# A change to a kernel

A Trainium2 kernel in raw Bass. Each change is traced through the code before it is run; then its result is given, and at the end why.

## The inputs

From the reference program:

~~~python
D_MODEL = 1024
BATCH = 1
SEQ = 1024
DEPTH = 2
GRID_W = 64
CTX_LEN = 256
HEAD_DIM = 64
ROPE_THETA = 10000.0
EPS = 1e-6
ATTN_SCALE = HEAD_DIM ** -0.5
Q_BLOCK = 128
ATT_WIDTH = D_MODEL // 2
ATT_HEADS = ATT_WIDTH // HEAD_DIM
ATT_KV_HEADS = ATT_HEADS // 4
ATT_GROUP = ATT_HEADS // ATT_KV_HEADS
ATT_KV_WIDTH = ATT_KV_HEADS * HEAD_DIM
POOL_WINDOWS = (2, 4, 8, 16)
POOL_WIDTH = D_MODEL // 4
POOL_GROUP_DIM = POOL_WIDTH // len(POOL_WINDOWS)
NA_WIDTH = D_MODEL // 4
NA_HEADS = NA_WIDTH // HEAD_DIM
NA_KH_MAX = 8
NA_KW = 16
MIX_WIDTH = ATT_WIDTH + POOL_WIDTH + NA_WIDTH
IN_SPLITS = (ATT_WIDTH, ATT_KV_WIDTH, ATT_KV_WIDTH, ATT_WIDTH,
             POOL_WIDTH, POOL_WIDTH,
             NA_WIDTH, NA_WIDTH, NA_WIDTH, NA_WIDTH)
IN_OFFSETS = tuple(int(o) for o in np.cumsum((0,) + IN_SPLITS))
IN_WIDTH = IN_OFFSETS[-1]
SPLIT_POINTS = IN_OFFSETS[1:-1]
DEPTH_2 = 1
CHUNK = 64
PLE_DIM = 256
FOX_HEADS = 8
FOX_HEAD_DIM = 64
RWKV_HEADS = 8
DECAY_LORA = 64
def setup_inputs(seed=0):
    out = dict(first_inputs(seed))
    for name, value in second_inputs(seed + 1).items():
        if name != "x":
            out[name + "_2"] = value
    return out
def setup_inputs(seed=0):
    import zlib
    import numpy as np
    out = dict(_drawn_inputs(seed))
    spreads = {}
    factors = {'att_q_gain': 8.0,
     'att_k_gain': 8.0,
     'pool_scale': 3.705,
     'na_q_gain': 8.0,
     'na_k_gain': 8.0,
     'na_rpb': 8.0,
     'k_k_2': 3.84,
     'gn_g_2': 4.255,
     'gn_b_2': 22.029,
     'g_ple_2': 200.0,
     'g_ffn_2': 3.304,
     'conv_b_2': 3.218,
     'p_2': 8.0,
     'w_ple_gate_2': 8.0,
     'w_ple_up_2': 8.0}
    for name, (base, spread) in spreads.items():
        noise = np.random.default_rng([zlib.crc32(name.encode()), seed]).standard_normal(out[name].shape)
        drawn = base * np.exp(spread * noise) if base else spread * noise
        out[name] = __import__('jax').numpy.asarray(drawn.astype(out[name].dtype))
    for name, factor in factors.items():
        out[name] = (out[name] * factor).astype(out[name].dtype)
    return out
~~~

## The kernel

This version passes the check below. Parts that the changes do not touch are left out, as marked.

~~~python
from contextlib import ExitStack
import concourse.bass as bass
import numpy as np
from concourse import mybir
ACT = mybir.ActivationFunctionType
ALU = mybir.AluOpType
AX_X = mybir.AxisListType.X
F32 = mybir.dt.float32
F32R = mybir.dt.float32r
P = 128
D = 1024
KD = D // P
SEQ = 1024
CTX = 256
TOK = SEQ + CTX
HD = 64
GRID_W = 64
ROWS = SEQ // GRID_W
DEPTH = 2
BANK = 512
# ... lines 21 to 25 left out
NA_HEADS = 4
NA_SLOTS = 16
RPB_ROW = 2 * GRID_W - 1
CHUNK = 64
# ... lines 30 to 32 left out
FOX_TILES = 4
C_LOW = 32
R_TILES = 4
R_ALL = 3 * R_TILES + 2
R_HEADS = 2 * R_TILES
N_CHUNKS = SEQ // CHUNK
LEVELS = 6
GN_EPS = 64e-5
DECAY_RATE = float(np.exp(-0.5))
def constants():
    ident = np.eye(P, dtype=np.float32)
# ... lines 44 to 50 left out
    half = 16
    freq = (np.float32(10000.0) ** (-np.arange(half, dtype=np.float32) / np.float32(half))).astype(np.float32)
    t = np.arange(SEQ)
    pos = np.where((np.arange(P) % 64 < 32)[:, None], (t // GRID_W)[None], (t % GRID_W)[None]).astype(np.float32)
    ang = (pos * freq[np.arange(P) % 16][:, None]).astype(np.float32)
    inv = np.zeros((P, 2, TOK), np.float32)
    for tile in range(2):
        for h in range(2):
            w = 2 ** (2 * tile + h + 1)
            for base, n in ((0, SEQ), (SEQ, CTX)):
                i = np.arange(n)
                cnt = np.minimum(i + w // 2 - 1, n - 1) - np.maximum(i - w // 2, 0) + 1
                inv[h * 64:(h + 1) * 64, tile, base:base + n] = (1.0 / cnt)[None]
    c = np.arange(GRID_W)
    c0 = np.clip(c - 8, 0, GRID_W - 16)
# ... lines 66 to 81 stand in the diff
        minus_row[part:part + heads] = np.kron(-np.eye(heads), np.ones((1, P)))
    pick = np.zeros((P, NORM_TILES, 2 * NORM_TILES), np.float32)
    spread = np.zeros((2 * NORM_TILES, NORM_TILES, P), np.float32)
    for tile in range(NORM_TILES):
        for h in range(2):
            pick[h * HD:(h + 1) * HD, tile, 2 * tile + h] = 1.0 / HD
            spread[2 * tile + h, tile, h * HD:(h + 1) * HD] = 1.0
    running = np.ones((P, SEQ), np.float32)
    running[:, ::CHUNK] = 0.0
    return {
        "c_minus_row": minus_row, "c_running": running, "c_pick": pick, "c_spread": spread,
# ... lines 93 to 99 stand in the diff
        self.eng, self.sem, self.n = eng, sem, 0
    def done(self, ins):
        self.n = self.n + 1
        ins.then_inc(self.sem, 1)
        self.eng.wait_ge(self.sem, self.n)
class Program:
    def __init__(self, nc, ins, out, stack):
        self.nc, self.ins, self.out, self.stack = nc, ins, out, stack
        self.acc = stack.enter_context(nc.psum_tensor("acc", [P, 2, 3 * BANK], F32))
        self.aux = stack.enter_context(nc.psum_tensor("aux", [P, 2, BANK], F32))
        self.names = 0
        self.semaphores = []
    def sbuf(self, st, name, shape, dtype=F32, side="left"):
        self.names += 1
        return st.enter_context(self.nc.sbuf_tensor(f"{name}_{self.names}", shape, dtype, side=side))
    def pair(self, st, name, shape, side="left"):
        return (self.sbuf(st, name + "_hi", shape, F32R, side), self.sbuf(st, name + "_lo", shape, F32R, side))
    def sem(self, name):
        self.names += 1
        self.semaphores.append(self.nc.alloc_semaphore(f"{name}_{self.names}"))
        return self.semaphores[-1]
# ... lines 121 to 126 left out
def load(pg, pairs):
    loaded = pg.sem("operands_loaded")
    with pg.nc.Block() as block:
        @block.sync
        def _(sp):
            for dst, src in pairs:
                sp.dma_start(dst, src).then_inc(loaded, 16)
            sp.wait_ge(loaded, 16 * len(pairs))
# ... lines 135 to 141 left out
        self.loaded = [pg.sem("weights_loaded") for _ in range(2)]
        self.rounded, self.parted = pg.sem("weights_rounded"), pg.sem("weights_parted")
        self.first_rounded = pg.sem("first_weights_rounded")
        self.half = nk // 2
        self.half_loaded, self.half_parted = pg.sem("half_loaded"), pg.sem("half_parted")
def stream_weights(sp, tile_of, w, n):
    first = tile_of(0, 0)
    sp.dma_start(w.raw[:, 0, :w.half], first[:, :w.half]).then_inc(w.half_loaded, 16)
    sp.dma_start(w.raw[:, 0, w.half:], first[:, w.half:]).then_inc(w.loaded[0], 16)
# ... lines 151 to 162 left out
    for j, (b, ks, loaded, parted) in enumerate(pieces):
# ... lines 164 to 178 left out
def multiply(nc, pe, w, rhs, acc, chunks, nk, acc_ready, acc_free, n, turns=1):
    hi, lo = rhs
    def product(b, c0, cn, k):
        out, cols, kr = acc[:, b, c0:c0 + cn], slice(c0, c0 + cn), k + b * (turns - 1) * nk
# ... lines 183 to 192 left out
        for c0, cn in chunks:
# ... lines 194 to 207 left out
MAIN = [(0, BANK), (BANK, BANK)]
# ... lines 209 to 211 left out
def gemm_store(pg, w_of, n, rhs, z, chunks, nk=KD, func=None, loads=()):
# ... lines 213 to 216 left out
        acc_ready, acc_free, loaded = pg.sem("acc_ready"), pg.sem("acc_free"), pg.sem("operands_loaded")
# ... lines 218 to 242 left out
def gemm_gate(pg, w_of, n, rhs, y, y0, chunks, func=ACT.Silu):
# ... lines 244 to 277 left out
def gemm_residual(pg, w_of, n, rhs, x, parts, nk, store=None):
# ... lines 279 to 314 left out
def feature_norm(pg, cn, x, h, width, parts, x_dram=None, loads=()):
    nc = pg.nc
    chunks = [c for c in BOTH if c[0] < width]
    with ExitStack() as st:
        sq = pg.sbuf(st, "squares", [P, 2, width])
        total = pg.sbuf(st, "squares_sum", [P, width])
        n_tiles = width // P
# ... lines 322 to 331 left out
        operands = pg.sem("operands_loaded")
# ... lines 333 to 382 left out
                nc.vector.scalar_tensor_tensor(diag[:], cn["ident"][:].unsqueeze(1).to_broadcast([P, n_tiles, P]), float(D),
                                               rstd[:].unsqueeze(2).to_broadcast([P, n_tiles, P]), ALU.mult, ALU.mult).then_inc(diag_ready, 1)
# ... lines 385 to 416 left out
def part_tiles(pg, tiles, dst, loads=()):
# ... lines 418 to 420 left out
    loaded = pg.sem("operands_loaded")
# ... lines 422 to 439 left out
def head_norm(pg, cn, jobs, width, rope):
    nc, I = pg.nc, pg.ins
    chunks = [c for c in BOTH if c[0] < width]
    n = len(jobs)
    heads = 2 * n
    with ExitStack() as st:
# ... lines 446 to 449 left out
        if rope:
            turned, level = pg.sbuf(st, "turned", [P, SEQ]), pg.sbuf(st, "level", [P, SEQ])
        loaded, sq_ready, sq_used = pg.sem("operands_loaded"), pg.sem("squares_ready"), pg.sem("squares_used")
        rms_ready, inverted, spread_ready, normed = pg.sem("rms_ready"), pg.sem("inverted"), pg.sem("spread_ready"), pg.sem("normed")
        rot_ready, rot_used, level_ready, done = pg.sem("rot_ready"), pg.sem("rot_used"), pg.sem("level_ready"), pg.sem("done")
# ... lines 455 to 542 left out
                    mm = nc.tensor.transpose(pg.aux[:, g % 2, j * P:(j + 1) * P], tile, cn["ident"][:])
# ... lines 544 to 550 left out
    def __init__(self, q, maxima, blocks, v, k=None, keys=None, bias=None):
        self.q, self.k, self.keys, self.maxima, self.blocks, self.v, self.bias = q, k, keys, maxima, blocks, v, bias
def pair_attention(pg, cn, pairs, q_cols, totals, ring, beside=None, mask=None):
# ... lines 554 to 557 left out
    exps, blocks, first_exp = [], [], []
    for p, pair in enumerate(pairs):
        first_exp.append(len(exps))
        for q0, qn, tiles in pair.blocks:
# ... lines 562 to 575 left out
    at = 2 * len(exps)
    for b in reversed(range(len(blocks))):
        first, last, p, q0, qn = blocks[b]
        at = min(at - 1, 2 * first - 3)
# ... lines 580 to 588 left out
    order = [task for at in sorted(tasks) if at < 0 for task in tasks[at]]
# ... lines 590 to 623 left out
        inverse = pg.sbuf(st, "inverse", [P, BANK])
# ... lines 625 to 633 left out
        halves = (slice(0, HD), slice(HD, P))
# ... lines 635 to 865 left out
    for g, (u0, count, dst) in enumerate(groups):
# ... lines 867 to 874 left out
        sums = pg.sbuf(st, "sums", [P, 2])
        inv_sums = pg.sbuf(st, "inv_sums", [P, 2])
        turns, value = [pg.aux[:, 0, :]] + [pg.acc[:, b, 2 * BANK:] for b in range(2)], pg.aux[:, 1, :]
# ... lines 878 to 880 left out
        out_ready, out_copied, own = pg.sem("out_ready"), pg.sem("out_copied"), pg.sem("dve_step")
# ... lines 882 to 985 left out
        self.pg, self.cn, self.l, self.mod, self.gains = pg, cn, l, mod, (gain_x, gain_c)
# ... lines 987 to 991 left out
        self.rows = pg.sbuf(st, "rows", [2, self.n * P])
        self.bias = pg.sbuf(st, "bias", [P, self.n])
        self.gain = pg.sbuf(st, "gain", [P, KD])
        self.loaded = [pg.sem("weights_loaded") for _ in range(2)]
        self.small, self.acc_ready, self.copied = pg.sem("small_loaded"), pg.sem("acc_ready"), pg.sem("row_copied")
        self.cond_ready, self.turned, self.own = pg.sem("cond_ready"), pg.sem("turned"), pg.sem("dve_step")
# ... lines 998 to 1000 left out
        tiles = self.pg.ins["w_mod"][self.l, g * self.wide:(g + 1) * self.wide].rearrange("t p k n -> p t k n")
# ... lines 1002 to 1006 left out
        nc, I, l = self.pg.nc, self.pg.ins, self.l
# ... lines 1008 to 1032 left out
            mm = nc.tensor.transpose(self.pg.aux[:, 0, 2 * m:2 * m + 2], self.rows[:, m * P:(m + 1) * P], self.cn["ident"][0:2, 0:2])
# ... lines 1034 to 1036 left out
        step = Counter(dve, self.own)
# ... lines 1038 to 1064 left out
def pooling(pg, l, z, out, parts, modulation_in):
    nc, I = pg.nc, pg.ins
    width = TOK if len(parts) == 2 else SEQ
    chunks = BOTH if len(parts) == 2 else MAIN
    with ExitStack() as st:
        inv = pg.sbuf(st, "inv_count", [P, 2, TOK])
# ... lines 1071 to 1073 left out
        loaded, own, cleared = pg.sem("operands_loaded"), pg.sem("dve_step"), pg.sem("weights_cleared")
        pooled, mixed = pg.sem("pooled"), pg.sem("mixed")
        m = modulation_in(st)
        with nc.Block() as block:
# ... lines 1078 to 1095 left out
            def _(dve):
# ... lines 1097 to 1100 left out
                for s0, n in parts:
# ... lines 1102 to 1104 left out
                    for tile in range(2):
# ... lines 1106 to 1120 left out
                        done = nc.vector.tensor_tensor(z[:, tile, s0:s0 + n], mid, z[:, tile, s0:s0 + n], ALU.subtract)
# ... lines 1122 to 1141 left out
    nc, I = pg.nc, pg.ins
# ... lines 1143 to 1149 left out
        cleared, loaded, own = pg.sem("cleared"), pg.sem("masks_loaded"), pg.sem("dve_step")
# ... lines 1151 to 1194 left out
    nc, I = pg.nc, pg.ins
# ... lines 1196 to 1224 left out
def mixers(pg, cn, l, feats, st, next_modulation):
    nc, I = pg.nc, pg.ins
# ... lines 1227 to 1231 left out
    with ExitStack() as att:
        kv_heads, n_tiles = 2, TOK // P
# ... lines 1234 to 1248 left out
        by_head = lambda t: mix[:, t, 0:2 * BANK].rearrange("p (h n) -> p h n", h=2)
        def query_pair(p):
            kv = p // 2
            maxima = [[(c0, min(428, TOK - c0), []) for c0 in range(0, TOK, 428)] for qb in range(SEQ // P)] + [[(SEQ, CTX, [])] for qb in range(q_ctx)]
            blocks = [(q0, BANK, [(t, 0, False) for t in range(n_tiles)]) for q0, _ in MAIN]
# ... lines 1254 to 1257 left out
        pair_attention(pg, cn, [query_pair(p) for p in range(4)], SEQ + q_ctx * P, [by_head(5), total[:]], 4, by_head(4))
# ... lines 1259 to 1267 left out
    with ExitStack() as na:
# ... lines 1269 to 1280 left out
        inner = pg.sbuf(na, "bias_inner", [P, NA_HEADS, 10, GRID_W])
        na_bias(pg, l, table, inner)
        units, groups = [], []
        for h in range(NA_HEADS):
            lo, kt = h % 2 * HD, 2 + h // 2
            for qb in range(SEQ // P + q_ctx):
                q = z[lo:lo + HD, h // 2, qb * P:(qb + 1) * P]
                v_of = lambda t: v_tok[:, t, h * HD:(h + 1) * HD]
                k_of = lambda c0, cw: z[lo:lo + HD, kt, c0:c0 + cw]
# ... lines 1290 to 1477 left out
def forget_sums(pg, cn, h, c_parts, minus_c):
    nc, I = pg.nc, pg.ins
    n = FOX_TILES * 2
    with ExitStack() as st:
# ... lines 1482 to 1487 left out
        loaded, made, act_step, own = pg.sem("operands_loaded"), pg.sem("logits_made"), pg.sem("act_step"), pg.sem("dve_step")
# ... lines 1489 to 1504 left out
                    mm = nc.tensor.transpose(pg.aux[:, 0, t * n:(t + 1) * n], c_sum[:, t * P:(t + 1) * P], cn["ident"][0:n, 0:n])
# ... lines 1506 to 1535 left out
def forgetting_attention(pg, cn, h, yT):
    nc, I = pg.nc, pg.ins
    n_heads, n_tiles = FOX_TILES * 2, SEQ // P
    with ExitStack() as st:
# ... lines 1540 to 1552 left out
        with ExitStack() as prep:
            gains = pg.sbuf(prep, "gains", [P, 2])
            rows, masks = pg.sbuf(prep, "minus_row", [P, n_heads * P]), pg.sbuf(prep, "causal", [P, 2, P])
# ... lines 1556 to 1564 left out
        def forgetting_pair(p):
# ... lines 1566 to 1575 left out
            blocks = [(q0, BANK, [(t, max(0, t * P - q0), t * P >= q0) for t in range((q0 + BANK) // P)]) for q0, _ in MAIN]
            return Pair(q[:, p, :], maxima, blocks, lambda t, hh: v_tok[:, t, (2 * p + hh) * HD:(2 * p + hh + 1) * HD], k=k[:, p, :],
                        bias=lambda t, hh: minus_c[:, t, 2 * p + hh:2 * p + hh + 1])
        pair_attention(pg, cn, [forgetting_pair(p) for p in range(FOX_TILES)], SEQ,
                       [k[:, 0, :].rearrange("p (h n) -> p h n", h=2), total[:]], 3, mask=causal[:, 1, :])
def round_operands(pg, pairs):
    done = pg.sem("rounded")
# ... lines 1583 to 1588 left out
def rwkv_prepare(pg, cn, z, cols, a_in, b_in, bonus, end_decay):
    nc, I = pg.nc, pg.ins
    with ExitStack() as st:
        lora = pg.sbuf(st, "lora", [P, R_TILES * P])
        running = pg.sbuf(st, "running", [P, SEQ])
        total, before, inv, cur, prev, kk, sq, rk = (
            pg.sbuf(st, k, [P, SEQ]) for k in ("total", "before", "inv_decay", "decay", "prev_decay", "kk", "sq", "r_k"))
        sigs, rates = pg.sbuf(st, "sig", [P, 2, SEQ]), pg.sbuf(st, "rate", [P, 2, SEQ])
        loaded, turned = pg.sem("operands_loaded"), pg.sem("tanh_done")
# ... lines 1598 to 1601 left out
        own = pg.sem("dve_step")
        with nc.Block() as block:
# ... lines 1604 to 1609 left out
            def _(act):
# ... lines 1611 to 1622 left out
                for p in range(R_TILES):
# ... lines 1624 to 1626 left out
                    nc.scalar.activation(sq[:], flat(pg.aux[:]), ACT.Sqrt, scale=float(HD)).then_inc(krms_ready, 1)
# ... lines 1628 to 1632 left out
                    nc.scalar.activation(inv[:], total[:], ACT.Exp, scale=DECAY_RATE).then_inc(decay_ready, 1)
                    nc.scalar.activation(prev[:], before[:], ACT.Exp, scale=-DECAY_RATE).then_inc(decay_ready, 1)
# ... lines 1635 to 1637 left out
            def _(pe):
                pe.wait_ge(loaded, 48)
                pe.wait_ge(turned, 2)
                def low_rank(p):
                    for part, lo, used in ((0, 0, sig_ready), (1, HD, rate_ready)):
                        if p >= 1:
                            pe.wait_ge(used, p)
# ... lines 1645 to 1664 left out
            def _(dve):
                step = Counter(dve, own)
                tt, stt = nc.vector.tensor_tensor, nc.vector.scalar_tensor_tensor
                dve.wait_ge(loaded, 48)
                for p in range(R_TILES):
# ... lines 1670 to 1678 left out
                    nc.vector.tensor_tensor_scan(total[:], running[:], sig, 0.0, ALU.mult, ALU.add).then_inc(total_ready, 1)
                    dve.wait_ge(total_ready, 2 * p + 1)
                    tt(before[:], total[:], sig, ALU.subtract).then_inc(total_ready, 1)
# ... lines 1682 to 1689 left out
                    tt(kk[:], kk[:], sq[:], ALU.mult).then_inc(kk_scaled, 1)
# ... lines 1691 to 1695 left out
                    stt(bonus[:, p, :], flat(pg.aux[:]), float(HD), v, ALU.mult, ALU.mult).then_inc(tile_done, 1)
                dve.wait_ge(tile_done, R_TILES)
            @block.gpsimd
            def _(pool):
                for p in range(R_TILES):
# ... lines 1701 to 1703 left out
                    pool.wait_ge(decay_ready, 3 * p + 3)
                    nc.gpsimd.tensor_tensor(b_in[:, p, :], kk[:], rates[:, p % 2], ALU.mult).then_inc(scaled, 1)
                    nc.gpsimd.tensor_tensor(k, k, inv[:], ALU.mult).then_inc(scaled, 1)
                    pool.wait_ge(scaled, 4 * p + 2)
                    nc.gpsimd.tensor_tensor(b_in[:, p, :], b_in[:, p, :], inv[:], ALU.mult).then_inc(scaled, 1)
                    nc.gpsimd.tensor_tensor(r, r, cur[:], ALU.mult).then_inc(scaled, 1)
# ... lines 1710 to 1723 stand in the diff
        if t + 1 < n_tiles:
            done = 0
            for i, s in enumerate(inner_steps):
                order.append((t + 1, s, None))
                while done < len(outer_steps) and (done + 1) * Q <= (i + 1) * len(outer_steps):
                    order.append((t, None, outer_steps[done]))
                    done += 1
# ... lines 1731 to 1781 stand in the diff
                                c0 = i * BANK + p * P
                                mm = nc.tensor.transpose(dst[:, c0:c0 + P], src[:, p, t * P:(t + 1) * P], cn["ident"][:])
# ... lines 1784 to 1856 stand in the diff
                    if s_in is not None:
                        inner(t, s_in)
                    else:
                        outer(t, *s_out)
            @block.vector
# ... lines 1862 to 1947 stand in the diff
        w = pg.sbuf(st, "w_gate_up", [P, R_TILES * P])
        sq, rstds = pg.sbuf(st, "sq", [P, SEQ]), pg.sbuf(st, "rstd", [P, 2, SEQ])
        eps = pg.sbuf(st, "gn_eps", [P, 1])
        loaded, eps_made = pg.sem("operands_loaded"), pg.sem("eps_made")
        gate_ready, mean_ready, centred, sq_ready = pg.sem("gate_ready"), pg.sem("mean_ready"), pg.sem("centred"), pg.sem("sq_ready")
        var_ready, std_ready, done, own = pg.sem("var_ready"), pg.sem("std_ready"), pg.sem("tile_done"), pg.sem("dve_step")
        with nc.Block() as block:
# ... lines 1955 to 1991 left out
            def _(dve):
                step = Counter(dve, own)
                tt, stt = nc.vector.tensor_tensor, nc.vector.scalar_tensor_tensor
                nc.vector.memset(eps[:], GN_EPS).then_inc(eps_made, 1)
                def centre(p):
                    dve.wait_ge(mean_ready, p + 1)
                    tt(y[:, p, :], y[:, p, :], pg.acc[:, 0, 0:SEQ], ALU.subtract).then_inc(centred, 1)
                centre(0)
                for p in range(R_TILES):
# ... lines 2001 to 2010 left out
                    tt(bonus[:, p, :], bonus[:, p, :], flat(pg.aux[:]), ALU.mult).then_inc(done, 1)
                dve.wait_ge(done, R_TILES)
def feed_forward_up(pg, h, conv, conv_b, t0, n, g):
    nc, I = pg.nc, pg.ins
    w_up = I["w_up_2"]
    hi, lo = g
    with ExitStack() as st:
# ... lines 2018 to 2023 left out
        with nc.Block() as block:
# ... lines 2025 to 2034 left out
            def _(act):
                act.sem_inc(raw_ready, 2)
                with act.Fori(0, n) as i:
                    for b in range(2):
                        act.wait_ge(acc_ready, 2 * i + b + 3)
                        act.wait_ge(raw_used, 2 * i + b + 1)
                        nc.scalar.copy(raw[:, b, 2:], pg.acc[:, b, 0:SEQ]).then_inc(raw_ready, 1)
# ... lines 2042 to 2075 left out
def second_block(pg, cn, x_dram):
    nc, I = pg.nc, pg.ins
    gates_dram = nc.dram_tensor("gates_spill", (P, 2 * KD, SEQ), F32, kind="Internal").ap()
    names = ("g_mix_2", "g_ffn_2", "g_ple_2", "w0_2", "a0_2", "k_k_2", "k_a_2", "r_k_2", "gn_g_2", "gn_b_2", "mu_shift_2", "conv_b_2")
    with ExitStack() as st:
        cols = {k: pg.sbuf(st, k, list(I[k].shape)) for k in names}
        conv = [pg.sbuf(st, "conv_w", [P, 2 * FF_TILES]) for _ in range(3)]
        gain = lambda name: (lambda k: cols[name][:, k:k + 1])
        with ExitStack() as join:
            with ExitStack() as mix:
                y_fox = pg.sbuf(mix, "y_fox", [P, FOX_TILES, SEQ], side="right")
                with ExitStack() as rw:
# ... lines 2088 to 2099 left out
                    a_in, b_in = pg.sbuf(rw, "a_in", [P, R_TILES, SEQ]), pg.sbuf(rw, "b_in", [P, R_TILES, SEQ])
# ... lines 2101 to 2138 left out
def build(nc, ins, out):
    with ExitStack() as stack:
        pg = Program(nc, ins, out, stack)
        cn = {k: pg.sbuf(stack, k, [P, P]) for k in ("ident", "head_mean", "rot", "mean")}
        cn["eps"] = pg.sbuf(stack, "eps", [P, 1])
        pg.ones = pg.sbuf(stack, "ones", [P, 1])
        cn["ident_r"] = pg.sbuf(stack, "ident_rounded", [P, P], F32R)
        made = pg.sem("constants_made")
        loaded = pg.sem("constants_loaded")
# ... lines 2148 to 2179 left out
def lay_out(name, a):
    if name in _TOKENS:
        tokens, width = a.shape[-2:]
# ... lines 2183 to 2218 left out
~~~

## The check

Each version is built for the chip and then run in the instruction-level simulator with its race detector on. The run must end, and the outputs must be finite and agree with the reference within bounds. A version can fail by a data race, a semaphore race, a deadlock, NaN or inf, wrong values, a read of memory that it has not written, or a refusal by the build. The simulator fills memory that was never written with NaN and refuses most reads of bytes that still belong to an earlier tile.

## Change 1, to the kernel above

~~~diff
--- before.py
+++ after.py
@@ -66,16 +66,14 @@
     col = ((c[None] >= c0[:, None]) & (c[None] < c0[:, None] + 16)).astype(np.float32)
     col = np.concatenate([col, col], 0)
     causal = np.where(np.tril(np.ones((P, P), bool)), 0.0, NEG).astype(np.float32)
-    i, tt = np.arange(P)[:, None], np.arange(P)[None]
-    same = (i // CHUNK) == (tt // CHUNK)
-    strict = (same & (i < tt)).astype(np.float32)
-    incl = (same & (i <= tt)).astype(np.float32)
-    levels = []
+    i, tt = np.arange(P)[:, None] % CHUNK, np.arange(CHUNK)[None]
+    lower = []
     m = 1
     while m < CHUNK:
-        lower = (i // (2 * m) == tt // (2 * m)) & (i // m % 2 == 0) & (tt // m % 2 == 1)
-        levels.append(lower.astype(np.float32))
+        lower.append((i // (2 * m) == tt // (2 * m)) & (i // m % 2 == 0) & (tt // m % 2 == 1))
         m *= 2
+    upper = [np.concatenate([half.T for half in np.split(level, 2)], 0) for level in lower]
+    scan = np.stack([i < tt, i <= tt, i == tt] + lower + upper, 1).astype(np.float32)
     heads = FOX_TILES * 2
     minus_row = np.zeros((P, heads * P), np.float32)
     for part in (0, C_LOW):
@@ -93,7 +91,7 @@
         "c_ident": ident, "c_head_mean": head_mean, "c_rot": rot, "c_flip": np.kron(np.eye(2), np.eye(GRID_W)[::-1]).astype(np.float32),
         "c_cos": np.cos(ang).astype(np.float32), "c_sin": np.sin(ang).astype(np.float32),
         "c_inv": inv, "c_colmask": col, "c_causal": np.stack([causal, causal.T], 1),
-        "c_strict": strict, "c_incl": incl, "c_levels": np.stack(levels, 1),
+        "c_scan": scan,
     }
 class Counter:
     def __init__(self, eng, sem):
@@ -1710,14 +1708,15 @@
                 pool.wait_ge(scaled, 4 * R_TILES)
 def rwkv_scan(pg, cn, z, a_in, b_in, end_decay):
     nc, I = pg.nc, pg.ins
-    H, n_tiles = R_HEADS, SEQ // P
-    AB, AK, RB, RK, TURN_BK, TURN_V, FIRST = range(7)
-    inner_steps = [AB, AK, RB, RK, TURN_BK, TURN_V, FIRST]
-    for j in range(1, LEVELS):
-        inner_steps += [("g", j)] + ([("t", j)] if j < LEVELS - 1 else []) + [("tt", j)]
+    H, n_tiles, pairs = R_HEADS, SEQ // P, R_TILES
+    AB, TURN_AB, AK, RB, RK, TURN_BK, TURN_V = range(7)
+    inner_steps = [AB, TURN_AB, AK, TURN_V, ("n", 0), ("nt", 0), RB, ("g", 1), ("p", 1), RK, ("n", 1), ("nt", 1), TURN_BK]
+    for j in range(2, LEVELS - 1):
+        inner_steps += [("g", j), ("p", j), ("n", j), ("nt", j)]
+    inner_steps += [("p", LEVELS - 1), ("nt", LEVELS - 1)]
     Q = len(inner_steps)
     at = {s: i for i, s in enumerate(inner_steps)}
-    at["g", 0] = at[FIRST]
+    by_act = [s in (TURN_AB, TURN_V) or (isinstance(s, tuple) and s[0] in ("g", "p")) for s in inner_steps]
     outer_steps = [(ci, s) for ci in range(2) for s in range(4)]
     order = [(0, s, None) for s in inner_steps]
     for t in range(n_tiles):
@@ -1731,51 +1730,77 @@
         else:
             order += [(t, None, s) for s in outer_steps]
     with ExitStack() as st:
-        masks = {k: pg.sbuf(st, k, [P, P]) for k in ("strict", "incl")}
-        levels = pg.sbuf(st, "levels", [P, LEVELS, P])
-        ab_t = pg.sbuf(st, "ab_t", [P, H, P])
-        level_t = pg.sbuf(st, "level_t", [P, 2, H, P])
-        inv = pg.sbuf(st, "inverse", [P, H, P])
-        inv_t = pg.sbuf(st, "inverse_t", [P, 2, H, P])
-        g_sb = pg.sbuf(st, "g", [P, H, P])
-        ak_t, rb_t, rk_t = (pg.sbuf(st, k, [P, 2, H, P]) for k in ("ak_t", "rb_t", "rk_t"))
+        masks = pg.sbuf(st, "masks", [P, 3 + 2 * LEVELS, CHUNK])
+        strict, incl, eye = (masks[:, i, :] for i in range(3))
+        ab_t, ab = pg.sbuf(st, "ab_t", [P, 2, H, CHUNK]), pg.sbuf(st, "ab", [P, 2, H, CHUNK])
+        level_t, level = pg.sbuf(st, "level_t", [P, 2, H, CHUNK]), pg.sbuf(st, "level", [P, 2, H, CHUNK])
+        inv, inv_t = pg.sbuf(st, "inverse", [P, 2, H, CHUNK]), pg.sbuf(st, "inverse_t", [P, 2, H, CHUNK])
+        whole_t = pg.sbuf(st, "whole_inverse_t", [P, 2, H, CHUNK])
+        g_sb, p_sb = pg.sbuf(st, "g", [P, H, CHUNK]), pg.sbuf(st, "p", [P, H, CHUNK])
+        ak_t, rb_t, rk_t = (pg.sbuf(st, k, [P, 2, H, CHUNK]) for k in ("ak_t", "rb_t", "rk_t"))
         tok = pg.sbuf(st, "token_major", [P, 2, 3, R_TILES * P])
-        x_sb, u_sb = pg.sbuf(st, "x", [P, H * CHUNK]), pg.sbuf(st, "u", [P, H * CHUNK])
+        x_sb, u_sb = pg.sbuf(st, "x", [P, pairs, CHUNK]), pg.sbuf(st, "u", [P, H, CHUNK])
         state = pg.sbuf(st, "state", [P, R_TILES, P])
-        region = [pg.acc[:, b, 0:SEQ] for b in range(2)]
-        by_head = [r.rearrange("p (h n) -> p h n", h=H) for r in region]
-        ps_x, ps_u = pg.aux[0:CHUNK, 0, :], pg.aux[0:CHUNK, 1, :]
-        ps_s, ps_y = pg.acc[:, 0, SEQ:SEQ + BANK], pg.acc[0:CHUNK, 1, SEQ:SEQ + BANK]
-        loaded, made, used = pg.sem("masks_loaded"), pg.sem("inner_made"), pg.sem("inner_used")
-        level_ready, start_ready, pool_step = pg.sem("level_ready"), pg.sem("inverse_started"), pg.sem("pool_step")
+        region = [pg.acc[:, b, 0:2 * BANK] for b in range(2)]
+        blocks = [r.rearrange("p (b n) -> p b n", b=2)[:, :, 0:pairs * CHUNK] for r in region]
+        ps_x, ps_s = (pg.aux[:, b, 0:pairs * CHUNK].rearrange("p (a n) -> p a n", n=CHUNK) for b in range(2))
+        ps_u = pg.aux[:, :, pairs * CHUNK:2 * pairs * CHUNK]
+        ps_y = [pg.acc[:, b, 2 * BANK:2 * BANK + pairs * CHUNK].rearrange("p (a n) -> p a n", n=CHUNK) for b in range(2)]
+        loaded, made = pg.sem("masks_loaded"), pg.sem("inner_made")
+        used = (pg.sem("used_by_dve"), pg.sem("used_by_act"))
+        level_t_ready, level_ready = pg.sem("level_t_ready"), pg.sem("level_ready")
         x_ready, x_copied, u_ready, u_copied = pg.sem("x_ready"), pg.sem("x_copied"), pg.sem("u_ready"), pg.sem("u_copied")
         sum_ready, state_ready, y_ready, y_copied = pg.sem("sum_ready"), pg.sem("state_ready"), pg.sem("y_ready"), pg.sem("y_copied")
-        own = pg.sem("dve_step")
-        def head(ap, h, t):
-            return ap[h % 2 * HD:(h % 2 + 1) * HD, h // 2, t * P:(t + 1) * P]
-        def slot(h):
-            return h % 2 * (H // 2) + h // 2
-        r_of = lambda h, t: head(z[:, 0:R_TILES, :], h, t)
-        k_of = lambda h, t: head(z[:, R_TILES:2 * R_TILES, :], h, t)
-        a_of = lambda h, t: head(a_in, h, t)
-        b_of = lambda h, t: head(b_in, h, t)
+        sum_begun, own = pg.sem("sum_begun"), pg.sem("dve_step")
+        halves = (slice(0, CHUNK), slice(CHUNK, P))
+        def wait_used(eng, t, s):
+            act, i = by_act[at[s]], at[s]
+            per_tile, before = sum(b == act for b in by_act), sum(b == act for b in by_act[:i + 1])
+            eng.wait_ge(used[act], t * per_tile + before)
         with nc.Block() as block:
             @block.sync
             def _(sp):
-                sp.dma_start(masks["strict"][:], I["c_strict"]).then_inc(loaded, 16)
-                sp.dma_start(masks["incl"][:], I["c_incl"]).then_inc(loaded, 16)
-                sp.dma_start(levels[:], I["c_levels"]).then_inc(loaded, 16)
+                sp.dma_start(masks[:], I["c_scan"]).then_inc(loaded, 16)
             @block.tensor
             def _(pe):
+                def by_feature(out, lhs, rhs, t):
+                    for p in range(pairs):
+                        for odd in range(2):
+                            for ci in range(2):
+                                tokens = slice(t * P + ci * CHUNK, t * P + (ci + 1) * CHUNK)
+                                mm = nc.tensor.matmul(out[halves[ci], odd, p * CHUNK:(p + 1) * CHUNK], lhs[halves[odd], p, tokens],
+                                                      rhs[halves[odd], p, tokens], start=True, stop=True)
+                    return mm
+                def by_chunk(out, lhs, rhs):
+                    for p in range(pairs):
+                        for ci in range(2):
+                            for odd in range(2):
+                                mm = nc.tensor.matmul(out[halves[odd], ci, p * CHUNK:(p + 1) * CHUNK], lhs(halves[ci], odd * pairs + p),
+                                                      rhs(halves[ci], odd * pairs + p), start=True, stop=True)
+                    return mm
+                def by_parity(out, lhs, rhs):
+                    for p in range(pairs):
+                        for odd in range(2):
+                            for ci in range(2):
+                                mm = nc.tensor.matmul(out[halves[ci], odd, p * CHUNK:(p + 1) * CHUNK], lhs(halves[odd], ci * pairs + p),
+                                                      rhs(halves[odd], ci * pairs + p), start=True, stop=True)
+                    return mm
                 def inner(t, s):
                     q = t * Q + at[s]
-                    dst, heads = region[q % 2], by_head[q % 2]
+                    dst, out = region[q % 2], blocks[q % 2]
                     if q >= 2:
-                        pe.wait_ge(used, q - 1)
+                        wait_used(pe, (q - 2) // Q, inner_steps[(q - 2) % Q])
+                    of = lambda ap: (lambda rows, i: ap[rows, i, :])
+                    identity = lambda rows, i: eye[rows, :]
                     if s in (AB, AK, RB, RK):
-                        lhs, rhs = {AB: (b_of, a_of), AK: (k_of, a_of), RB: (b_of, r_of), RK: (k_of, r_of)}[s]
-                        for h in range(H):
-                            mm = nc.tensor.matmul(heads[:, slot(h)], lhs(h, t), rhs(h, t), start=True, stop=True)
+                        r, k = z[:, 0:R_TILES, :], z[:, R_TILES:2 * R_TILES, :]
+                        lhs, rhs = {AB: (b_in, a_in), AK: (k, a_in), RB: (b_in, r), RK: (k, r)}[s]
+                        mm = by_feature(out, lhs, rhs, t)
+                    elif s == TURN_AB:
+                        if t == 0:
+                            pe.wait_ge(loaded, 16)
+                        wait_used(pe, t, AB)
+                        mm = by_chunk(out, of(ab_t[:, t % 2]), identity)
                     elif s == TURN_BK:
                         for i, src in enumerate((b_in, z[:, R_TILES:2 * R_TILES, :])):
                             for p in range(R_TILES):
@@ -1784,73 +1809,83 @@
                     elif s == TURN_V:
                         for p in range(R_TILES):
                             mm = nc.tensor.transpose(dst[:, p * P:(p + 1) * P], z[:, 2 * R_TILES + p, t * P:(t + 1) * P], cn["ident"][:])
-                    elif s == FIRST:
-                        pe.wait_ge(level_ready, t * LEVELS + 1)
-                        for h in range(H):
-                            mm = nc.tensor.matmul(heads[:, h], level_t[:, t * LEVELS % 2, h, :], cn["ident"][:], start=True, stop=True)
                     else:
                         kind, j = s
                         if kind == "g":
+                            pe.wait_ge(level_t_ready, t * (LEVELS - 1) + j + 1)
+                            wait_used(pe, t, ("n", j - 1))
+                            mm = by_chunk(out, of(level_t[:, (t * (LEVELS - 1) + j) % 2]), of(inv[:, (j - 1) % 2]))
+                        elif kind == "p":
                             pe.wait_ge(level_ready, t * LEVELS + j + 1)
-                            pe.wait_ge(used, t * Q + (at[FIRST] if j == 1 else at["t", j - 1]) + 1)
+                            wait_used(pe, t, ("nt", j - 1))
+                            mm = by_parity(out, of(level[:, (t * LEVELS + j) % 2]), of(inv_t[:, (j - 1) % 2]))
+                        elif kind == "n":
+                            if j == 0:
+                                pe.wait_ge(level_ready, t * LEVELS + 1)
+                                mm = by_parity(out, identity, of(level[:, t * LEVELS % 2]))
+                            else:
+                                wait_used(pe, t, ("g", j))
+                                wait_used(pe, t, ("nt", j - 1))
+                                mm = by_parity(out, of(inv_t[:, (j - 1) % 2]), of(g_sb))
+                        elif j == 0:
+                            pe.wait_ge(level_t_ready, t * (LEVELS - 1) + 1)
+                            mm = by_chunk(out, identity, of(level_t[:, t * (LEVELS - 1) % 2]))
                         else:
-                            pe.wait_ge(used, t * Q + at["g", j] + 1)
-                            if j == 1:
-                                pe.wait_ge(start_ready, t + 1)
-                            else:
-                                pe.wait_ge(used, t * Q + at["tt", j - 1] + 1)
-                        for h in range(H):
-                            lhs, rhs = {"g": (level_t[:, (t * LEVELS + j) % 2, h, :], inv[:, h, :]),
-                                        "t": (inv_t[:, t % 2, h, :], g_sb[:, h, :]),
-                                        "tt": (g_sb[:, h, :], inv_t[:, t % 2, h, :])}[kind]
-                            mm = nc.tensor.matmul(heads[:, h], lhs, rhs, start=True, stop=True)
+                            wait_used(pe, t, ("p", j))
+                            wait_used(pe, t, ("n", j - 1))
+                            mm = by_chunk(out, of(inv[:, (j - 1) % 2]), of(p_sb))
                     mm.then_inc(made, 1)
                 def outer(t, ci, s):
-                    n, b = 2 * t + ci, t % 2
-                    rows, cols = slice(ci * CHUNK, (ci + 1) * CHUNK), slice(ci * CHUNK, (ci + 1) * CHUNK)
+                    n, b, rows = 2 * t + ci, t % 2, halves[ci]
                     pair = lambda ap, p: ap[:, p, n * CHUNK:(n + 1) * CHUNK]
-                    mine = lambda h: slice(h * CHUNK, (h + 1) * CHUNK)
-                    value = lambda h: tok[rows, b, 2, h * HD:(h + 1) * HD]
+                    both = [(p, odd) for p in range(pairs) for odd in range(2)]
+                    column = lambda p, odd: slice((2 * p + odd) * HD, (2 * p + odd + 1) * HD)
                     if s == 0:
                         pe.wait_ge(state_ready, n + 1)
-                        pe.wait_ge(used, t * Q + at[TURN_V] + 1)
+                        wait_used(pe, t, AK)
+                        wait_used(pe, t, TURN_V)
                         if n >= 1:
                             pe.wait_ge(x_copied, n)
-                        for p in range(R_TILES):
-                            nc.tensor.matmul(ps_x[:, p * P:(p + 1) * P], pair(a_in, p), state[:, p, :],
+                            pe.wait_ge(u_copied, n)
+                        for p, odd in both:
+                            nc.tensor.matmul(ps_x[halves[odd], p, :], pair(a_in, p), state[:, p, odd * HD:(odd + 1) * HD],
                                              start=(p == 0), stop=False, skip_group_check=True)
-                        for h in range(H):
-                            mm = nc.tensor.matmul(ps_x[:, mine(h)], ak_t[rows, b, slot(h), cols], value(h),
+                        for p, odd in both:
+                            mm = nc.tensor.matmul(ps_x[halves[odd], p, :], ak_t[rows, b, odd * pairs + p, :], tok[rows, b, 2, column(p, odd)],
                                                   start=False, stop=True, skip_group_check=True)
                         mm.then_inc(x_ready, 1)
                     elif s == 1:
-                        if n >= 1:
-                            pe.wait_ge(y_copied, 2 * n)
-                        for h in range(H):
-                            nc.tensor.matmul(ps_y[:, mine(h)], state[:, h // 2, h % 2 * HD:(h % 2 + 1) * HD], pair(z, h // 2),
-                                             start=(h == 0), stop=False, skip_group_check=True)
-                        for h in range(H):
-                            nc.tensor.matmul(ps_y[:, mine(h)], value(h), rk_t[rows, b, slot(h), cols],
+                        wait_used(pe, t, RK)
+                        wait_used(pe, t, TURN_BK)
+                        for p, odd in both:
+                            mm = nc.tensor.matmul(ps_s[halves[odd], p, :], tok[rows, b, 1, column(p, odd)], tok[rows, b, 2, column(p, odd)],
+                                                  start=(p == 0), stop=False, skip_group_check=True)
+                        mm.then_inc(sum_begun, 1)
+                        if n >= 2:
+                            pe.wait_ge(y_copied, n - 1)
+                        for p, odd in both:
+                            nc.tensor.matmul(ps_y[n % 2][halves[odd], p, :], state[:, p, odd * HD:(odd + 1) * HD], pair(z, p),
+                                             start=(p == 0), stop=False, skip_group_check=True)
+                        for p, odd in both:
+                            nc.tensor.matmul(ps_y[n % 2][halves[odd], p, :], tok[rows, b, 2, column(p, odd)], rk_t[rows, b, odd * pairs + p, :],
                                              start=False, stop=False, skip_group_check=True)
-                        for p in range(R_TILES):
-                            nc.tensor.matmul(ps_s[:, p * P:(p + 1) * P], tok[rows, b, 1, p * P:(p + 1) * P],
-                                             tok[rows, b, 2, p * P:(p + 1) * P], start=(p == 0), stop=False, skip_group_check=True)
                     elif s == 2:
                         pe.wait_ge(x_copied, n + 1)
-                        pe.wait_ge(used, (t + 1) * Q)
-                        if n >= 1:
-                            pe.wait_ge(u_copied, n)
-                        for h in range(H):
-                            mm = nc.tensor.matmul(ps_u[:, mine(h)], inv_t[rows, b, slot(h), cols], x_sb[rows, mine(h)], start=True, stop=True)
+                        pe.wait_ge(sum_begun, n + 1)
+                        wait_used(pe, t, ("nt", LEVELS - 1))
+                        for p, odd in both:
+                            mm = nc.tensor.matmul(ps_u[rows, odd, p * CHUNK:(p + 1) * CHUNK], whole_t[halves[odd], b, ci * pairs + p, :],
+                                                  x_sb[halves[odd], p, :], start=False, stop=True, skip_group_check=True)
                         mm.then_inc(u_ready, 1)
                     else:
                         pe.wait_ge(u_copied, n + 1)
-                        for p in range(R_TILES):
-                            mm = nc.tensor.matmul(ps_s[:, p * P:(p + 1) * P], tok[rows, b, 0, p * P:(p + 1) * P],
-                                                  u_sb[rows, p * P:(p + 1) * P], start=False, stop=True, skip_group_check=True)
+                        wait_used(pe, t, RB)
+                        for p, odd in both:
+                            mm = nc.tensor.matmul(ps_s[halves[odd], p, :], tok[rows, b, 0, column(p, odd)], u_sb[rows, odd * pairs + p, :],
+                                                  start=False, stop=True, skip_group_check=True)
                         mm.then_inc(sum_ready, 1)
-                        for h in range(H):
-                            mm = nc.tensor.matmul(ps_y[:, mine(h)], u_sb[rows, mine(h)], rb_t[rows, b, slot(h), cols],
+                        for p, odd in both:
+                            mm = nc.tensor.matmul(ps_y[n % 2][halves[odd], p, :], u_sb[rows, odd * pairs + p, :], rb_t[rows, b, odd * pairs + p, :],
                                                   start=False, stop=True, skip_group_check=True)
                         mm.then_inc(y_ready, 1)
                 for t, s_in, s_out in order:
@@ -1862,86 +1897,110 @@
             def _(dve):
                 step = Counter(dve, own)
                 tt = nc.vector.tensor_tensor
-                across = lambda m: m.unsqueeze(1).to_broadcast([P, H, P])
+                across = lambda m: m.unsqueeze(1).unsqueeze(1).to_broadcast([P, 2, pairs, CHUNK])
+                four = lambda ap: ap.rearrange("p (b a) n -> p b a n", b=2)
                 nc.vector.memset(state[:], 0.0).then_inc(state_ready, 1)
-                dve.wait_ge(loaded, 48)
+                dve.wait_ge(loaded, 16)
                 def inner(t, s):
                     q, b = t * Q + at[s], t % 2
-                    src, heads = region[q % 2], by_head[q % 2]
+                    src = region[q % 2]
+                    heads = blocks[q % 2].rearrange("p b (a n) -> p b a n", n=CHUNK)
                     dve.wait_ge(made, q + 1)
                     if s == AB:
-                        op = tt(ab_t[:], heads, across(masks["strict"][:]), ALU.mult)
+                        if t >= 2:
+                            dve.wait_ge(level_t_ready, (t - 1) * (LEVELS - 1))
+                        op = tt(four(ab_t[:, b]), heads, across(strict), ALU.mult)
                     elif s in (AK, RB, RK):
                         if t >= 2 and s == AK:
                             dve.wait_ge(y_ready, 2 * (t - 1))
-                        dst, m = {AK: (ak_t, "strict"), RB: (rb_t, "incl"), RK: (rk_t, "incl")}[s]
-                        op = tt(dst[:, b], heads, across(masks[m][:]), ALU.mult)
+                        dst, m = {AK: (ak_t, strict), RB: (rb_t, incl), RK: (rk_t, incl)}[s]
+                        op = tt(four(dst[:, b]), heads, across(m), ALU.mult)
                     elif s == TURN_BK:
                         op = nc.vector.tensor_copy(tok[:, b, 0:2, :], src.rearrange("p (a n) -> p a n", a=2))
-                    elif s == TURN_V:
-                        op = nc.vector.tensor_copy(tok[:, b, 2, :], src[:, 0:BANK])
-                    elif s == FIRST:
-                        op = tt(inv[:], heads, across(cn["ident"][:]), ALU.add)
-                    elif s[0] == "g":
-                        op = nc.vector.tensor_copy(g_sb[:], heads)
-                    elif s[0] == "t":
-                        op = tt(inv[:], inv[:], heads, ALU.add)
                     else:
-                        op = tt(inv_t[:, b], inv_t[:, b], heads, ALU.add)
-                    op.then_inc(used, 1)
+                        kind, j = s
+                        if kind == "n":
+                            before = across(eye) if j == 0 else four(inv[:, (j - 1) % 2])
+                            op = tt(four(inv[:, j % 2]), before, heads, ALU.add)
+                        else:
+                            before = across(eye) if j == 0 else four(inv_t[:, (j - 1) % 2])
+                            op = tt(four(whole_t[:, b] if j == LEVELS - 1 else inv_t[:, j % 2]), before, heads, ALU.add)
+                    op.then_inc(used[0], 1)
                 def outer(t, ci, s):
                     n = 2 * t + ci
                     if s == 3:
                         dve.wait_ge(sum_ready, n + 1)
                         if n >= 1:
                             dve.wait_ge(state_ready, n + 1)
-                        sums = ps_s.rearrange("p (a n) -> p a n", a=R_TILES)
-                        step.done(tt(state[0:HD, :, 0:HD], state[0:HD, :, 0:HD], sums[0:HD, :, 0:HD], ALU.add))
-                        step.done(tt(state[HD:P, :, HD:P], state[HD:P, :, HD:P], sums[HD:P, :, HD:P], ALU.add))
+                        for odd in range(2):
+                            block = state[halves[odd], :, odd * HD:(odd + 1) * HD]
+                            step.done(tt(block, block, ps_s[halves[odd]], ALU.add))
                         tt(state[:], state[:], end_decay[:, :, n:n + 1].to_broadcast([P, R_TILES, P]), ALU.mult).then_inc(state_ready, 1)
                 for t, s_in, s_out in order:
-                    if s_in is not None:
+                    if s_in is None:
+                        outer(t, *s_out)
+                    elif not by_act[at[s_in]]:
                         inner(t, s_in)
-                    else:
-                        outer(t, *s_out)
             @block.scalar
             def _(act):
-                for t, s_in, s_out in order:
-                    if s_out is None:
-                        continue
-                    ci, s = s_out
-                    n, rows = 2 * t + ci, slice(ci * CHUNK, (ci + 1) * CHUNK)
+                def inner(t, s):
+                    q, b = t * Q + at[s], t % 2
+                    act.wait_ge(made, q + 1)
+                    heads = blocks[q % 2]
+                    flat_of = lambda ap: ap.rearrange("p (b a) n -> p b (a n)", b=2)
+                    if s == TURN_V:
+                        if t >= 2:
+                            act.wait_ge(y_ready, 2 * (t - 1))
+                        op = nc.scalar.copy(tok[:, b, 2, :], region[q % 2][:, 0:BANK])
+                    elif s == TURN_AB:
+                        if t >= 2:
+                            act.wait_ge(level_ready, (t - 1) * LEVELS)
+                        op = nc.scalar.copy(flat_of(ab[:, b]), heads)
+                    else:
+                        op = nc.scalar.copy(flat_of(g_sb[:] if s[0] == "g" else p_sb[:]), heads)
+                    op.then_inc(used[1], 1)
+                def outer(t, ci, s):
+                    n, rows = 2 * t + ci, halves[ci]
                     if s == 0:
                         act.wait_ge(x_ready, n + 1)
-                        nc.scalar.copy(x_sb[rows, :], ps_x).then_inc(x_copied, 1)
+                        nc.scalar.copy(x_sb[:], ps_x).then_inc(x_copied, 1)
                     elif s == 2:
                         act.wait_ge(u_ready, n + 1)
-                        nc.scalar.copy(u_sb[rows, :], ps_u).then_inc(u_copied, 1)
+                        nc.scalar.copy(u_sb[rows].rearrange("p (b a) n -> p b (a n)", b=2), ps_u[rows]).then_inc(u_copied, 1)
                     elif s == 3:
                         act.wait_ge(y_ready, n + 1)
-                        tokens = slice(n * CHUNK, (n + 1) * CHUNK)
-                        heads = ps_y.rearrange("p (a b n) -> p a b n", b=2, n=CHUNK)
-                        for odd in range(2):
-                            nc.scalar.copy(a_in[odd * HD:(odd + 1) * HD, :, tokens], heads[:, :, odd, :]).then_inc(y_copied, 1)
+                        nc.scalar.copy(a_in[:, :, n * CHUNK:(n + 1) * CHUNK], ps_y[n % 2]).then_inc(y_copied, 1)
+                for t, s_in, s_out in order:
+                    if s_in is None:
+                        outer(t, *s_out)
+                    elif by_act[at[s_in]]:
+                        inner(t, s_in)
+                act.wait_ge(y_copied, N_CHUNKS)
             @block.gpsimd
             def _(pool):
-                pool.wait_ge(loaded, 48)
-                across = lambda m: m.unsqueeze(1).to_broadcast([P, H, P])
-                def level(t, j):
+                pool.wait_ge(loaded, 16)
+                across = lambda i: masks[:, 3 + i, :].unsqueeze(1).to_broadcast([P, H, CHUNK])
+                def transposed(t, j):
+                    n = t * (LEVELS - 1) + j
+                    if n >= 2:
+                        before_t, before_j = (n - 2) // (LEVELS - 1), (n - 2) % (LEVELS - 1)
+                        pool.wait_ge(made, before_t * Q + at[("g", before_j) if before_j else ("nt", 0)] + 1)
+                    nc.gpsimd.tensor_tensor(level_t[:, n % 2], ab_t[:, t % 2], across(j), ALU.mult).then_inc(level_t_ready, 1)
+                def straight(t, j):
                     n = t * LEVELS + j
                     if n >= 2:
-                        pool.wait_ge(made, (n - 2) // LEVELS * Q + at["g", (n - 2) % LEVELS] + 1)
-                    nc.gpsimd.tensor_tensor(level_t[:, n % 2], ab_t[:], across(levels[:, j, :]), ALU.mult).then_inc(level_ready, 1)
+                        before_t, before_j = (n - 2) // LEVELS, (n - 2) % LEVELS
+                        pool.wait_ge(made, before_t * Q + at[("p", before_j) if before_j else ("n", 0)] + 1)
+                    nc.gpsimd.tensor_tensor(level[:, n % 2], ab[:, t % 2], across(LEVELS + j), ALU.mult).then_inc(level_ready, 1)
                 for t in range(n_tiles):
-                    pool.wait_ge(used, t * Q + at[AB] + 1)
-                    level(t, 0)
-                    pool.wait_ge(level_ready, t * LEVELS + 1)
-                    if t >= 2:
-                        pool.wait_ge(y_ready, 2 * (t - 1))
-                    nc.gpsimd.tensor_tensor(inv_t[:, t % 2], level_t[:, t * LEVELS % 2], across(cn["ident"][:]), ALU.add).then_inc(start_ready, 1)
-                    pool.wait_ge(start_ready, t + 1)
+                    wait_used(pool, t, AB)
+                    transposed(t, 0)
+                    wait_used(pool, t, TURN_AB)
+                    straight(t, 0)
                     for j in range(1, LEVELS):
-                        level(t, j)
+                        if j < LEVELS - 1:
+                            transposed(t, j)
+                        straight(t, j)
 def rwkv_finish(pg, cn, z, cols, y, bonus):
     nc, I = pg.nc, pg.ins
     with ExitStack() as st:
~~~

### Trace

1. Hunks in order.
 - Constants: `c_strict`, `c_incl` and `c_levels` are replaced by `c_scan`, a stack on axis 1 of 3 + 6 + 6 masks, [128, 15, 64].
 - Step list: new `TURN_AB`, `("n",j)`, `("nt",j)`, `("p",j)`, and a `by_act` list.
 - Buffers: head blocks shrink to 64 columns. New are `ab`, `level`, `whole_t`, `p_sb`, a doubled `inv`, and `used` split in two.
 - PSUM: `region` banks keep 256 columns each, `ps_x` and `ps_s` share the aux banks with `ps_u`, and `ps_y` gets two banks.
 - PE: `by_feature`, `by_chunk`, `by_parity`, and new outer products with `sum_begun`.
 - DVE, ACT and Pool streams are rewritten.

2. Masks. `i` is `arange(P) % 64` as a column and `tt` is 64 wide, so each entry is [128, 64]. `upper` splits into two 64x64 halves, transposes each and joins them. `masks` is [P, 3 + 2*6, 64], which matches. Pool's `across(j)` picks 3+j (lower) and `across(LEVELS + j)` picks 9+j (upper). `eye` is an identity on both halves. Whether left-out lines still name `c_strict` cannot be seen.

3. Step list by hand: AB0, TURN_AB1, AK2, TURN_V3, n0 4, nt0 5, RB6, g1 7, p1 8, RK9, n1 10, nt1 11, TURN_BK12, then g,p,n,nt for j=2..4 at 13..24, p5 25, nt5 26. Q=27. It is odd, but q is global, so regions still alternate. `wait_used` counts only the owning engine's steps up to and including s. ACT has 11 per tile and DVE 16. Both engines walk `order`, so the counts match, and each semaphore has one incrementing engine.

4. Layout and algebra. `by_feature` writes partitions ci, bank odd; `four` then indexes `odd*pairs+p`, the chunk layout. TURN_AB goes through `by_chunk`: lhs `ab_t(halves[ci], odd*pairs+p)`, out `[halves[odd], ci]`, so `ab` has partitions by parity and index ci*pairs+p.
 - g = level_t.T @ inv, chunk inputs, parity output.
 - p = level.T @ inv_t, parity inputs, chunk output.
 - n = inv_t.T @ g, parity inputs, chunk output, added to `inv` in chunk layout.
 - nt = inv.T @ p, chunk inputs, parity output, added to `inv_t` in parity layout.
 These are inv·L·inv and its transpose. Level 5 needs only nt5, from inv[0], p and inv_t[0], which are the j=4 results. The omitted g5 and level_t 5 are read by nothing.

5. Do different PE row tiles meet in one bank? `by_feature` has row tile odd and bank odd; `by_chunk` has row ci and bank ci; `by_parity` has row odd and bank odd. All separate. At s==2, `whole_t[halves[odd]]` goes to bank odd. For ci=0 and odd=1, aux bank 1 was last written by s==1's `ps_s` with row tile 0. `pe.wait_ge(sum_begun, n + 1)` orders exactly that pair. Bank 0 is ordered by `x_copied`. Reuse of a region is ordered by the used wait for q-2.

6. Is `start=False` on `ps_u` sound? At s==0 `start=(p == 0)` runs for both odd, clearing aux bank 0 over quadrants 0-1, then 2-3. At s==1 the same occurs for bank 1. The Trainium skill's PSUM page says the clear takes the whole 2 KiB bank on written quadrants, so columns 256..511 are clear too. `ps_u` therefore overwrites. Its writes clear nothing, so `ps_s` columns 0..255 keep their bits, and s==3 accumulates properly. n=0, n=1 and n=15 all repeat this.

7. Bank collisions between engines. Chunk n, s==0 waits `state_ready` n+1 (DVE has read `ps_s` of n-1), `x_copied` n and `u_copied` n. ACT copies `ps_x` from bank 0 while PE writes bank 1: disjoint. s==2 waits `x_copied` n+1. ACT reads `ps_u` in both banks and PE's next aux write waits `u_copied` n+1. DVE reads `ps_s` only after `sum_ready`, hence after the u copy. `ps_y[n % 2]`: n=2 waits `y_copied` 1, n=15 waits 14, which is chunk n-2 copied; one increment per chunk now. Nothing is open here.

8. Outer operands. x: `a_in` pair [128,64] times state columns of parity odd gives tokens × values on `halves[odd]`. The off-diagonal state blocks stay zero from the memset, so K=128 is right. `x_sb[halves[odd], p]` pairs with `whole_t[halves[odd], b, ci*pairs+p]`. u lands in `u_sb[rows, odd*pairs+p]`, matching `tok[rows]` and `rb_t[rows]`. `ps_y` has values on partitions by parity, columns tokens, so the copy [P,4,64] into `a_in` fits. `state[halves[odd], :, odd*HD:...]` and `ps_s[halves[odd]]` are both [64,4,64].

9. SBUF reuse on one slot.
 - `g_sb`: n_j precedes g_{j+1} on PE and ACT waits `made`. `p_sb`: nt_j precedes p_{j+1}.
 - `inv[j%2]`: readers g_{j-1} and nt_{j-1} precede n_j. `inv_t`: p_{j-1} and n_{j-1} precede nt_j. At tile t+1, n0 overwrites inv_4, last read by nt5 of t, earlier.
 - DVE reading its own previous `inv`: g_j waited used n(j-1) before its `made`, ACT's copy follows, and n_j follows that, so the chain through PE orders the read. For nt_j, n_j waited nt(j-1).
 - `ab_t` slot: at t=2 DVE waits `level_t_ready` 5, tile 0 complete. `ab`: ACT waits `level_ready` 6.
 - `whole_t`, `ak_t`, `rb_t`, `rk_t` and `tok` B/K: covered by DVE's `y_ready` 2(t-1) at AK; ACT has its own at TURN_V.

10. Pool. transposed n=2 (t=0, j=2) waits nt0 made, value 6. n=5 (t=1, j=0) has n-2=3, g3. n=39 has n-2=37, that is t=7, j=2, g2. straight n=6 has n-2=4, p4. n=47 has n-2=45, t=7, j=3, p3. Each names the true reader. No Pool instruction reads another Pool output, so the cross-core caution does not bite.

11. Could it stall? Pool's wait for level j names a PE step at least two levels earlier, and PE's g_j or p_j needs levels only up to j. AK of t=2 waits `y_ready` 2, chunks of tile 0, issued alongside inner 1. TURN_V is the same. PE, DVE and ACT keep one order, and every wait among them names an earlier entry, or PE's part of the same entry. No cycle appears.

12. First writes and legality. Matmuls fill columns 0..255 of each bank and `blocks` reads just those. TURN_V fills 0..511, read as 0:BANK. TURN_BK fills all 1024. `eye` on PE is preceded by `loaded` 16, and DVE and Pool wait it too. DVE takes one PSUM input, and Pool has SBUF only. The mask operand has three free dims with two zero steps, within three-dimensional patterns. The SBUF total falls, from about 74 KiB to about 65 KiB. One semaphore more is allocated in this phase.

13. Weighing. No fault was found. The riskiest new access is the `ps_u` write with `start=False` into aux bank 1 beside the open `ps_s` group. It is closed by `start=(p == 0)` at s==1 and by `pe.wait_ge(sum_begun, n + 1)`. Left over are the unseen users of the old constants and builder limits. The forecast is a pass.

Verdict before the run: it passes the check (chance of passing: 86 in 100).

### Result

The version passed the check. It also gave the right result on a Trainium2 chip.

## Why change 1 passed

A near version failed with a data race:

~~~text
PsumBankConflict: PSUM bank conflict (core 0): PE WRITE(aux) and the earlier PE WRITE(aux) both use PSUM bank 7, partitions 0-31, and nothing orders them: the earlier instruction is PE instruction #13977 and engine PE is only synchronized with PE instructions through #13970. PSUM collision: two Tensor Engine matmuls from different row tiles (stationary operands at SBUF partitions 0 and 64, tiling mode 64x64) write the same PSUM bank quadrant (partitions 0-63 and 0-63) without ordering. The PE array runs different row tiles of one tiling mode concurrently; on trn2 this is NRT error 1004 (PSUM_COLLISION) at 4 or more fp32 columns per matmul and silently wrong sums at 1-2 columns.
[cut]
~~~

From that version to this one:

~~~diff
--- before.py
+++ after.py
@@ -1752,5 +1752,5 @@
         x_ready, x_copied, u_ready, u_copied = pg.sem("x_ready"), pg.sem("x_copied"), pg.sem("u_ready"), pg.sem("u_copied")
         sum_ready, state_ready, y_ready, y_copied = pg.sem("sum_ready"), pg.sem("state_ready"), pg.sem("y_ready"), pg.sem("y_copied")
-        own = pg.sem("dve_step")
+        sum_begun, own = pg.sem("sum_begun"), pg.sem("dve_step")
         halves = (slice(0, CHUNK), slice(CHUNK, P))
         def wait_used(eng, t, s):
@@ -1859,6 +1859,7 @@
                         wait_used(pe, t, TURN_BK)
                         for p, odd in both:
-                            nc.tensor.matmul(ps_s[halves[odd], p, :], tok[rows, b, 1, column(p, odd)], tok[rows, b, 2, column(p, odd)],
-                                             start=(p == 0), stop=False, skip_group_check=True)
+                            mm = nc.tensor.matmul(ps_s[halves[odd], p, :], tok[rows, b, 1, column(p, odd)], tok[rows, b, 2, column(p, odd)],
+                                                  start=(p == 0), stop=False, skip_group_check=True)
+                        mm.then_inc(sum_begun, 1)
                         if n >= 2:
                             pe.wait_ge(y_copied, n - 1)
@@ -1871,4 +1872,5 @@
                     elif s == 2:
                         pe.wait_ge(x_copied, n + 1)
+                        pe.wait_ge(sum_begun, n + 1)
                         wait_used(pe, t, ("nt", LEVELS - 1))
                         for p, odd in both:
~~~

The easiest place to break is aux bank 1, which `ps_s` and half of `ps_u` share. With ci=0, step s==1 writes `ps_s[halves[odd], p, :]` from `tok[rows, b, 1, ...]`, stationary rows 0-63. Step s==2 with odd=1 writes `ps_u[rows, odd, ...]` from `whole_t[halves[odd], ...]`, stationary rows 64-127, into the same bank on partitions 0-63. The columns are disjoint, but that does not help.

The rule is in the message and in the Trainium skill's PSUM page: different row tiles may not write one bank at once, and software must order them. PE program order is not enough.

The near version lacks `mm.then_inc(sum_begun, 1)` and `pe.wait_ge(sum_begun, n + 1)`. Its message names aux, bank 7 (`acc` takes six banks, so aux bank 1), stationary partitions 0 and 64, and partitions 0-63. The pair is most likely s==1 and s==2 of an even chunk. With ci=1 both aux bank 1 writers use row tile 64.

In this version the wait puts a completed semaphore between them. Aux bank 0 is ordered by `x_copied`, and the later `ps_s` products by `u_copied`. Bits are sound too: `start=(p == 0)` at s==1 clears the bank before `ps_u` uses `start=False`.

The trace in hindsight. The forecast was right, and step 5 decided it: it names the pair ci=0, odd=1 and the line `pe.wait_ge(sum_begun, n + 1)`, which is what the near version lacks.

Step 9 is false in one case: "For nt_j, n_j waited nt(j-1)". At j=5 there is no `("n", 5)` in `inner_steps`; the order comes from `p5`, through `wait_used(pe, t, ("nt", j - 1))`. The conclusion holds.

The recounts agree: Q=27, 16 DVE and 11 ACT steps, the Pool reader indices, 74 KiB against 64.75 KiB, and one semaphore more (15 to 16).

The pass settles the doubt of step 2 about unseen users of the old constants, and the stall question of step 11.

To carry over. When K=64 matmuls from different partition halves are packed into shared PSUM banks, list for each bank and quadrant the row tile and tiling mode of successive writers, and require a wait on the earlier matmul's completion or an explicit drain wherever the row tile changes within one tiling mode, even with disjoint columns.
